# A change to a kernel

A Trainium2 kernel in raw Bass. Each change is traced through the code before it is run; then its result is given, and at the end why.

## The inputs

From the reference program:

~~~python
D_MODEL = 1024
BATCH = 1
SEQ = 256
DEPTH = 1
D_MIX = D_MODEL
CONV_WIDTH = D_MIX // 2
CONV_GROUPS = 8
CONV_K = 3
GLA_WIDTH = D_MIX - CONV_WIDTH
GLA_HEADS = 4
GLA_DV = GLA_WIDTH // GLA_HEADS
GLA_DK = GLA_DV // 2
GLA_RANK = 16
GLA_NORMALIZER = 16.0
GLA_CHUNK = 64
N_EXPERTS = 32
TOP_K = 4
D_FF = D_MODEL
SWIGLU_LIMIT = 7.0
SWIGLU_ALPHA = 1.702
MOE_BLOCK = 256
RMS_EPS = 1e-5
D_IN = 3 * CONV_WIDTH + 2 * GLA_HEADS * GLA_DK + 2 * GLA_WIDTH + GLA_RANK
kernel_name = "hybrid_conv_gla_moe_block"
_drawn_inputs = setup_inputs
def setup_inputs(seed: int = 0) -> dict:
    key = jax.random.key(seed)
    ks = jax.random.split(key, 17)
    f32 = jnp.float32
    def nrm(k, shape, scale):
        return jax.random.normal(k, shape, f32) * scale
    return {
        "x": nrm(ks[0], (BATCH, SEQ, D_MODEL), 1.0),
        "norm_mix_g": 1.0 + nrm(ks[1], (DEPTH, D_MODEL), 0.02),
        "w_in": nrm(ks[2], (DEPTH, D_MODEL, D_IN), D_MODEL ** -0.5),
        "conv_w": nrm(ks[3], (DEPTH, CONV_K, CONV_WIDTH), CONV_K ** -0.5),
        "w_gk_up": nrm(ks[4], (DEPTH, GLA_RANK, GLA_HEADS * GLA_DK), GLA_RANK ** -0.5),
        "b_gk_up": nrm(ks[5], (DEPTH, GLA_HEADS * GLA_DK), 0.1),
        "gla_norm_g": 1.0 + nrm(ks[6], (DEPTH, GLA_DV), 0.02),
        "w_out": nrm(ks[7], (DEPTH, D_MIX, D_MODEL), D_MIX ** -0.5),
        "norm_ffn_g": 1.0 + nrm(ks[8], (DEPTH, D_MODEL), 0.02),
        "w_router": nrm(ks[9], (DEPTH, D_MODEL, N_EXPERTS), D_MODEL ** -0.5),
        "b_router": nrm(ks[10], (DEPTH, N_EXPERTS), 0.01),
        "w_gate_up": nrm(ks[11], (DEPTH, N_EXPERTS, D_MODEL, 2 * D_FF), D_MODEL ** -0.5),
        "b_gate_up": nrm(ks[12], (DEPTH, N_EXPERTS, 2 * D_FF), 0.02),
        "w_down": nrm(ks[13], (DEPTH, N_EXPERTS, D_FF, D_MODEL), D_FF ** -0.5),
        "b_down": nrm(ks[14], (DEPTH, N_EXPERTS, D_MODEL), 0.02),
        "norm_final_g": 1.0 + nrm(ks[15], (D_MODEL,), 0.02),
    }
def setup_inputs(seed=0):
    import zlib
    import numpy as np
    out = dict(_drawn_inputs(seed))
    spreads = {}
    factors = {'gla_norm_g': 3.248,
     'b_router': 2.917,
     'b_gate_up': 6.225,
     'b_down': 7.204,
     'norm_final_g': 2.868}
    for name, (base, spread) in spreads.items():
        noise = np.random.default_rng([zlib.crc32(name.encode()), seed]).standard_normal(out[name].shape)
        drawn = base * np.exp(spread * noise) if base else spread * noise
        out[name] = jnp.asarray(drawn.astype(out[name].dtype))
    for name, factor in factors.items():
        out[name] = (out[name] * factor).astype(out[name].dtype)
    return out
~~~

## The kernel

This version passes the check below. Parts that the changes do not touch are left out, as marked.

~~~python
import numpy as np
import concourse.bass as bass
from concourse import mybir
from contextlib import ExitStack
P = 128
D = 1024
T = 256
TT = T // P
KT = D // P
CONV = 512
CT = CONV // P
TAPS = 3
HEADS = 4
# ... lines 14 to 16 left out
CH = 64
# ... lines 18 to 20 left out
E = 32
TOP = 4
# ... lines 23 to 25 left out
EPS = 1e-5
SLOTS = 64
BLOCKS = T // SLOTS
EXTRA = T * TOP // SLOTS
TABLE = E + 2 * EXTRA
SPLITS = P // E
assert SPLITS == 4
COL_BGK, COL_GLA, COL_CONV, COL_FFN, COL_MIX = 0, 2, 3, 3 + TAPS * CT, 3 + TAPS * CT + KT
NCOLS = COL_MIX + KT
# ... lines 35 to 40 stand in the diff
ITEM_CHUNKS = 6
HALF = 512
# ... lines 43 to 58 left out
def build(nc, x, cols_in, w_in, w_gk_down, w_gk_up, w_out, w_router, b_router, w_gate_up, b_gate_up, w_down, b_down, norm_final_g, out):
# ... lines 60 to 64 left out
    AX = mybir.AxisListType
    ds = bass.ds
# ... lines 67 to 69 left out
    with ctx:
        def sem(name):
            return ctx.enter_context(nc.semaphore(name))
        def at(name, shape, offset, dt=f32):
            return nc.alloc_sbuf_tensor_at(name, shape, dt, offset=LOW + offset)
        def row(names, offset, limit):
            made = []
            for name, shape, dt in names:
                made.append(at(name, shape, offset, dt))
                offset += -(-4 * int(np.prod(shape[1:])) // 32) * 32
            assert offset <= limit, (names[0][0], offset, limit)
            return made
# ... lines 82 to 84 left out
        xs = at("x_sb", [P, TT, D], 0)
        y_t = at("y_t", [P, KT, T], 8192)
        gu_sb, x_t, p_row, p_gate = row((("gu_sb", [P, 2, HALF], f32), ("x_t", [P, KT, SLOTS], f32),
                                         ("p_row", [P, TT, SLOTS], f32), ("p_gate", [P, TT, P], f32)), 8192, 16384)
        x_row = at("x_row", [P, HALF], 8192)
        z = at("z", [P, HALF], 8192 + 2048)
        gates4 = at("gates4", [P, TT, SPLITS, E], 8192 + 2048)
        gates_t = at("gates_t", [P, TT, P], 8192 + 3072)
# ... lines 93 to 106 stand in the diff
             ("hot", [E, BLOCKS - 1, EXTRA], f32), ("n_f", [1, BLOCKS - 1], f32)), 20480, KEPT)
        gk, la, lb, e_neg, e_rem, k_rem, reset, wgk, gkl = row((
            ("gk", [P, PAIRS, T], f32), ("la", [P, PAIRS, T], f32), ("lb", [P, PAIRS, T], f32),
            ("e_neg", [P, PAIRS, T], f32), ("e_rem", [P, PAIRS, T], f32), ("k_rem", [P, PAIRS, T], f32),
# ... lines 111 to 118 left out
        v_row, state, sc = row((
            ("v_row", [P, TT, HEADS * DV], f32), ("state", [P, NCH - 1, PAIRS, 2, DV], f32),
            ("sc", [P, TT, HEADS, P], f32)), slot_at(8), slot_at(9))
        g_t, sil, conv, u_t = row((
# ... lines 123 to 132 stand in the diff
        slot1x = at("slot1x", [P, BLOCKS, P], slot_at(SPARE[0]) + 12288)
        bank = [ctx.enter_context(nc.psum_tensor(f"bank{i}", [P, 512], f32)) for i in range(8)]
# ... lines 135 to 140 left out
        s_gfin = sem("g_final_loaded")
        s_slot = [sem(f"slot{i}_loaded") for i in range(RING)]
# ... lines 143 to 154 stand in the diff
        s_trA = sem("transposed_kept_act")
        s_trD = sem("transposed_kept_dve")
# ... lines 157 to 178 left out
        s_op = sem("out_projected")
        s_x2 = sem("x2_ready")
        s_lg = sem("logits_ready")
# ... lines 182 to 187 stand in the diff
        s_hot = sem("hot_ready")
        s_tab = sem("table_summed")
        s_items = sem("items_ready")
        s_table = sem("table_ready")
# ... lines 192 to 197 stand in the diff
        s_xT = sem("x_turned")
        s_xt = sem("x_t_ready")
# ... lines 200 to 215 left out
        s_out = sem("out_stored")
        s_dve = sem("dve_step")
# ... lines 218 to 224 stand in the diff
            return ring[mix_slot(c)][:, :].rearrange("p (k n) -> p k n", k=k)
        def weights(it, j):
# ... lines 227 to 229 left out
        def _(sp):
            for t in range(TT):
                sp.dma_start(xs[:, t, :], x_v[:, t, :]).then_inc(s_x[t], 16)
            for c in range(MIX_CHUNKS):
                if c >= MIX_SLOTS:
                    sp.wait_ge(s_used, c - MIX_SLOTS + 1)
                src = w_in[c] if c < WO else w_out[c - WO]
                sp.dma_start(ring[mix_slot(c)][:, :], src).then_inc(s_slot[mix_slot(c)], 16)
            def load(it, j, e):
                if isinstance(e, int):
                    src = w_gate_up[e, j] if j < 4 else w_down[e, j - 4]
                else:
                    src = (w_gate_up[ds(e, 1), j] if j < 4 else w_down[ds(e, 1), j - 4]).rearrange("e p n -> p (e n)")
                sp.dma_start(ring[expert_slot(it, j)][:, :], src).then_inc(s_slot[expert_slot(it, j)], 16)
# ... lines 244 to 285 left out
        def _(pool):
            steps = [0]
            def link(ins):
                steps[0] += 1
                ins.then_inc(s_pool, 1)
                pool.wait_ge(s_pool, steps[0])
# ... lines 292 to 317 left out
            pool.iota(table_f[:, 0:E], pattern=[[1, E]], base=0,
                      channel_multiplier=0, allow_small_or_imprecise_dtypes=True).then_inc(s_const, 1)
# ... lines 320 to 323 left out
            pool.wait_ge(s_used, MIX_CHUNKS + LAST + ITEM_CHUNKS - RING + 1)
# ... lines 325 to 327 left out
        def _(act_e):
            act_e.preload_act_table_set("natural_log_exp_and_others")
            act_e.dma_start(cols[:, :], cols_in).then_inc(s_cols, 16)
            act_e.dma_start(wgk[:, :, :], w_gk_down.rearrange("p (k r) -> p k r", k=KT)).then_inc(s_small, 16)
            act_e.dma_start(wgu[:, :, :], w_gk_up[0].rearrange("r (a p) -> r a p", p=P)).then_inc(s_small, 16)
# ... lines 333 to 349 stand in the diff
                for k in range(2 * i, 2 * i + 2):
                    c = slice((k % 2) * T, (k % 2 + 1) * T)
                    ins = act_e.activation(h_t[:, k, :], bank[i][:, c], ACT.Copy, scale=cols[:, COL_MIX + k:COL_MIX + k + 1])
                ins.then_inc(s_trA, 1)
            act_e.dma_start(wr[:, :, :], w_router.rearrange("p (k n) -> p k n", k=KT)).then_inc(s_late, 16)
            act_e.dma_start(br_bc[:, :], b_router.partition_broadcast(P)[:, 0, :]).then_inc(s_late, 16)
# ... lines 356 to 359 left out
            def keep(n):
                what, i = PROJ[n]
                src = bank[n % 4]
# ... lines 363 to 380 left out
            act_e.activation(la[:, :, :], lb[:, :, :], ACT.Ln, bias=one_c[:, 0:1]).then_inc(s_ln, 1)
            keep(3)
            act_e.wait_ge(s_cs, 1)
            act_e.activation(e_pos[:, :, :], lb[:, :, :], ACT.Exp, scale=1.0 / NORMALIZER).then_inc(s_ex, 1)
            act_e.activation(e_neg[:, :, :], lb[:, :, :], ACT.Exp, scale=-1.0 / NORMALIZER).then_inc(s_ex, 1)
            act_e.activation(e_rem[:, :, :], gk[:, :, :], ACT.Exp, scale=1.0 / NORMALIZER).then_inc(s_ex, 1)
# ... lines 387 to 389 left out
            act_e.activation(sil[:, :, :], g_t[:, :, :], ACT.Exp, scale=-1.0).then_inc(s_sg, 1)
            for n in range(7, 9):
                keep(n)
            for i in range(2):
                act_e.wait_ge(s_o, i + 1)
                act_e.activation(o_sq[:, 2 * i:2 * i + 2, :], bank[(7, 4)[i]][:, :].rearrange("p (a t) -> p a t", a=2),
                                 ACT.Square).then_inc(s_osq, 1)
            for i in range(2):
                act_e.wait_ge(s_ms, i + 1)
                o = o_r[:, 2 * i:2 * i + 2, :]
                act_e.activation(o, bank[5 + i][:, :].rearrange("p (a t) -> p a t", a=2), ACT.Ln,
# ... lines 401 to 421 stand in the diff
            def keep_gathered(it):
                act_e.wait_ge(s_xg, it + 1)
                act_e.copy(x_row[:, :], bank[3][:, :]).then_inc(s_xr, 1)
            def evacuate(it, following):
                def keep_gate_up(h):
                    act_e.wait_ge(s_used, it * ITEM_CHUNKS + (MIX_CHUNKS + 2 * h + 2))
                    act_e.copy(gu_sb[:, h, :], bank[h][:, :]).then_inc(s_guk, 1)
                def sigmoid(h):
                    act_e.wait_ge(s_gl, it * 2 + (h + 1))
                    act_e.activation(g_sig[:, :, :], g_lim[:, :, :], ACT.Sigmoid, scale=ALPHA).then_inc(s_sig, 1)
                act_e.wait_ge(s_pt, it + 1)
                act_e.copy(p_t[:, :], bank[3][:, 0:T]).then_inc(s_ptk, 1)
# ... lines 434 to 442 left out
                act_e.copy(z[:, :], bank[0][:, :]).then_inc(s_z, 1)
            keep_gathered(0)
            for it in range(E):
                if it == 2:
                    act_e.wait_ge(s_items, 1)
# ... lines 448 to 452 left out
                    evacuate(it, None)
            act_e.preload_act_table_set("natural_log_exp_and_others")
# ... lines 455 to 461 stand in the diff
            def link(ins):
# ... lines 463 to 484 stand in the diff
                dve.wait_ge(s_tr, i + 1)
                for k in range(2 * i, 2 * i + 2):
                    c = slice((k % 2) * T, (k % 2 + 1) * T)
                    ins = dve.tensor_scalar(h_t[:, k, :], bank[i][:, c], cols[:, COL_MIX + k:COL_MIX + k + 1], None, ALU.mult)
                ins.then_inc(s_trD, 1)
# ... lines 490 to 493 left out
            dve.wait_ge(s_const, 2)
# ... lines 495 to 498 left out
            link(dve.tensor_tensor_scan(out=lb[:, :, :].rearrange("p a t -> p (a t)"),
                                        data0=reset[:, :, :].rearrange("p a t -> p (a t)"),
                                        data1=la[:, :, :].rearrange("p a t -> p (a t)"),
                                        initial=0.0, op0=ALU.mult, op1=ALU.add))
# ... lines 503 to 518 left out
            def keep_scores(t):
                dve.wait_ge(s_sc, t + 1)
                src = bank[5 + t][:, :].rearrange("p (h c) -> p h c", h=HEADS)
# ... lines 522 to 524 left out
            for n in range(NCH - 1):
                dve.wait_ge(s_kv, n + 1)
                kv = bank[(6, 7, 4)[n]][:, :].rearrange("p (a b v) -> p a b v", a=PAIRS, b=2)
                for b in range(2):
# ... lines 529 to 531 left out
                    else:
                        for a in range(PAIRS):
                            last = (n + 1) * CH - 1
# ... lines 535 to 546 left out
            for i in range(2):
# ... lines 548 to 551 left out
                for j in range(TAPS):
                    for c in range(2 * i, 2 * i + 2):
                        w = cols[:, COL_CONV + j * CT + c:COL_CONV + j * CT + c + 1]
                        src = u_pad[:, c, j:j + T]
# ... lines 556 to 561 left out
            for i in range(2):
# ... lines 563 to 566 left out
                dve.tensor_tensor(y_t[:, CT + 2 * i:CT + 2 * i + 2, :], o_r[:, r, :], sil[:, r, :],
                                  ALU.mult).then_inc(s_ygla, 1)
            for i in range(2):
                r = slice(2 * i, 2 * i + 2)
                dve.wait_ge(s_pj, 12 + i)
                dve.tensor_tensor(y_t[:, r, :], two_tiles(11 + i), conv[:, r, :], ALU.mult).then_inc(s_yconv, 1)
            dve.wait_ge(s_late, 16 * 2)
# ... lines 574 to 613 stand in the diff
            link(dve.reciprocal(ngt[:, :], ngt[:, :]))
# ... lines 615 to 624 stand in the diff
                ins.then_inc(s_p, 1)
            def keep_turned(it):
                dve.wait_ge(s_xT, it + 1)
                g = cols[:, COL_FFN:COL_FFN + KT].rearrange("p (a f s) -> p a f s", a=2, s=1)
# ... lines 629 to 642 stand in the diff
                for a in range(b):
                    link(dve.tensor_tensor(place[:, b:b + 1], place[:, b:b + 1], bank[7][0:E, tot + a:tot + a + 1], ALU.add))
            link(dve.scalar_tensor_tensor(out=place[:, :], in0=place[:, :], scalar=1.0, in1=more[:, :],
                                          op0=ALU.add, op1=ALU.mult))
# ... lines 647 to 653 stand in the diff
            for a in range(2):
# ... lines 655 to 658 left out
            def activate(it, e, following):
                def biased(h):
                    dve.wait_ge(s_gu, it * 2 + (h + 1))
                    dve.tensor_tensor(gu_b[:, :, :, :],
                                      bank[2][:, :].rearrange("p (f a s) -> p a f s", a=2, f=4),
                                      bias_t[:, :, 4 * h:4 * h + 4, ds(e, 1)]
                                      .broadcast_to([P, 2, 4, SLOTS]), ALU.add).then_inc(s_gur, 1)
# ... lines 666 to 669 left out
                def multiplied(h):
                    dve.wait_ge(s_ul, it * 2 + (h + 1))
                    dve.wait_ge(s_gl, it * 2 + (h + 1))
                    dve.scalar_tensor_tensor(out=u_lim[:, :, :], in0=u_lim[:, :, :], scalar=1.0,
                                             in1=g_lim[:, :, :], op0=ALU.add, op1=ALU.mult).then_inc(s_um, 1)
                def activated(h):
                    dve.wait_ge(s_sig, it * 2 + (h + 1))
                    dve.wait_ge(s_um, it * 2 + (h + 1))
# ... lines 678 to 684 stand in the diff
                    multiplied(h)
                    activated(h)
                if following is not None:
# ... lines 688 to 692 left out
            with dve.If(n > E):
                dve.wait_ge(s_slot1x, 1)
                with dve.Fori(E, n) as it:
                    e = dve.value_load(table[0:1, ds(it, 1)], min_val=0, max_val=E - 1)
# ... lines 697 to 703 stand in the diff
            for t in range(TT):
                for nn in range(2):
                    dve.wait_ge(s_y, 4 * (E - 1) + (2 * t + nn + 1))
# ... lines 707 to 713 stand in the diff
                                         in1=g_bc[:, :], op0=ALU.mult, op1=ALU.mult).then_inc(s_fin, 1)
        @block.tensor
        def _(pe):
            mm = nc.tensor.matmul
            pe.wait_ge(s_const, 1)
            for t in range(TT):
                pe.wait_ge(s_h, t + 1)
                for k in range(KT):
                    ins = nc.tensor.transpose(bank[k // 2][:, (k % 2) * T + t * P:(k % 2) * T + (t + 1) * P],
                                              h_row[:, t, k * P:(k + 1) * P], ident[:, :])
                    if t == TT - 1 and k % 2 == 1:
                        ins.then_inc(s_tr, 1)
            pe.wait_ge(s_trA, 2)
            pe.wait_ge(s_trD, 2)
# ... lines 728 to 789 left out
            for i in range(2):
                dst = bank[(7, 4)[i]]
                for h in range(2 * i, 2 * i + 2):
                    for t in range(TT):
                        c0 = (h % 2) * T + t * P
                        mm(dst[:, c0:c0 + P], v_row[:, t, h * DV:(h + 1) * DV], sc[:, t, h, :], start=True, stop=False)
                        for n in range(2 * t, 2 * t + 2):
                            if n == 0:
                                continue
                            c1 = c0 + CH * (n % 2)
# ... lines 800 to 804 left out
            for i in range(2):
                pe.wait_ge(s_osq, i + 1)
                pe.wait_ge(s_sck, 2 * (i + 1))
                mm(bank[5 + i][:, :], ones[:, :], o_sq[:, 2 * i:2 * i + 2, :].rearrange("p a t -> p (a t)"),
                   start=True, stop=True).then_inc(s_ms, 1)
# ... lines 810 to 883 stand in the diff
                        ins = mm(bank[7][0:1, 128 + a * EXTRA:128 + (a + 1) * EXTRA],
# ... lines 885 to 890 stand in the diff
                for t in range(TT):
                    for nn in range(2):
                        i = 2 * t + nn
                        ins = mm(y_ps[t][nn][:, :], gates_t[i * E:(i + 1) * E, t, :], bdn[i * E:(i + 1) * E, :],
                                 start=True, stop=True, tile_position=(i * E, 0))
                ins.then_inc(s_mixed, 1)
            def products(it, following):
                def gate_up(j, ks):
                    h = j // 2
                    w = weights(it, j)
                    if 0 in ks:
                        pe.wait_ge(s_slot[expert_slot(it, j)], expert_loaded(it, j))
                    for kk in ks:
                        k = 4 * (j % 2) + kk
                        for a in range(2):
                            ins = mm(bank[h][a * SLOTS:(a + 1) * SLOTS, :], x_t[:, k, :], w[:, kk, a, :],
                                     start=k == 0, stop=k == KT - 1)
                    if 3 in ks:
                        ins.then_inc(s_used, 1)
                def down(j, ks):
# ... lines 911 to 918 left out
                    if k == KT - 1:
                        ins.then_inc(s_dn, 1)
                        pe.wait_ge(s_dn, it + 1)
                        pe.sem_inc(s_used, 1)
                    elif 3 in ks:
                        ins.then_inc(s_used, 1)
                def turn(h):
# ... lines 926 to 928 left out
                    for f in range(4):
                        ins = nc.tensor.transpose(bank[2][:, f * P:(f + 1) * P], gu_sb[:, h, f * P:(f + 1) * P], ident[:, :])
# ... lines 931 to 943 stand in the diff
                pe.wait_ge(s_av, it * 2 + 1)
# ... lines 945 to 947 left out
                if following is not None:
                    pe.wait_ge(s_p, following + 1)
# ... lines 950 to 961 left out
            for it in range(E):
                if it == 2:
                    pe.wait_ge(s_items, 1)
# ... lines 965 to 1007 left out
~~~

## The check

Each version is built for the chip and then run in the instruction-level simulator with its race detector on. The run must end, and the outputs must be finite and agree with the reference within bounds. A version can fail by a data race, a semaphore race, a deadlock, NaN or inf, wrong values, a read of memory that it has not written, or a refusal by the build. The simulator fills memory that was never written with NaN and refuses most reads of bytes that still belong to an earlier tile.

## Change 1, to the kernel above

~~~diff
--- before.py
+++ after.py
@@ -35,6 +35,7 @@
 CHUNK = 4096
 SLOT_BYTES = 4 * CHUNK
 RING = 11
+BIG = 3.0e38
 MIX_CHUNKS = 8
 MIX_SLOTS = 6
 QK, VV, GG, UU, CC, BB, WO = range(7)
@@ -93,14 +94,14 @@
         act, gu_b = row((("act", [P, F // P, SLOTS], f32), ("gu_b", [P, 2, 4, SLOTS], f32)), 16384, 20480)
         bdn = at("bdn", [P, HALF], 16384)
         (p_t, g_lim, u_lim, g_sig, bias_t, ident, ones, before, slot1, gates, rank1, chosen, table, table_f,
-         cols, ss, var, lnv, rstd, tmp2, eps_c, one_c, n_items, cnt, more, block_c, boff_c, exp_c, place, extra1,
+         cols, ss, ss3, rest, root, var, lnv, rstd, tmp2, eps_c, one_c, n_items, cnt, more, block_c, boff_c, exp_c, place, extra1,
          hot, n_f) = row((
              ("p_t", [P, T], f32), ("g_lim", [P, 4, SLOTS], f32), ("u_lim", [P, 4, SLOTS], f32),
              ("g_sig", [P, 4, SLOTS], f32), ("bias_t", [P, 2, F // P, E], f32), ("ident", [P, P], f32),
              ("ones", [P, P], f32), ("before", [P, P], f32), ("slot1", [P, P], f32), ("gates", [P, TT, E], f32),
              ("rank1", [P, TT, E], f32), ("chosen", [P, TT, E], f32), ("table", [1, 2 * TABLE], i32),
              ("table_f", [1, 2 * TABLE], f32), ("cols", [P, NCOLS], f32), ("ss", [P, TT], f32),
-             ("var", [P, TT], f32), ("lnv", [P, TT], f32), ("rstd", [P, TT], f32), ("tmp2", [P, TT], f32),
+             ("ss3", [P, 3], f32), ("rest", [P, 2], f32), ("root", [P, TT], f32), ("var", [P, TT], f32), ("lnv", [P, TT], f32), ("rstd", [P, TT], f32), ("tmp2", [P, TT], f32),
              ("eps_c", [P, 1], f32), ("one_c", [P, 1], f32), ("n_items", [1, 2], i32), ("cnt", [E, 1], f32),
              ("more", [E, BLOCKS - 1], f32), ("block_c", [E, BLOCKS - 1], f32), ("boff_c", [E, BLOCKS - 1], f32),
              ("exp_c", [E, 1], f32), ("place", [E, BLOCKS - 1], f32), ("extra1", [E, EXTRA], f32),
@@ -123,10 +124,10 @@
             ("g_t", [P, HEADS, T], f32), ("sil", [P, HEADS, T], f32), ("conv", [P, CT, T], f32),
             ("u_t", [P, CT, T], f32)), slot_at(9), slot_at(10))
         h_row = at("h_row", [P, TT, D], slot_at(9))
-        h_t, u_pad, wr, wr_g, br_bc, lg, gt, eq, cum, ex, lmax, ngt = row((
+        h_t, u_pad, wr, wr_g, br_bc, lg, left, ex, lmax, four, ngt = row((
             ("h_t", [P, KT, T], f32), ("u_pad", [P, CT, T + TAPS - 1], f32), ("wr", [P, KT, E], f32),
-            ("wr_g", [P, KT, E], f32), ("br_bc", [P, E], f32), ("lg", [P, TT, E], f32), ("gt", [P, TT, E], f32),
-            ("eq", [P, TT, E], f32), ("cum", [P, TT, E], f32), ("ex", [P, TT, E], f32), ("lmax", [P, TT, 8], f32),
+            ("wr_g", [P, KT, E], f32), ("br_bc", [P, E], f32), ("lg", [P, TT, E], f32), ("left", [P, TT, E], f32),
+            ("ex", [P, TT, E], f32), ("lmax", [P, TT, 8], f32), ("four", [P, TT, 8], f32),
             ("ngt", [P, TT], f32)), slot_at(10), slot_at(11))
         y_out = at("y_out", [P, TT, D], slot_at(SPARE[0]))
         g_bc = at("g_bc", [P, D], slot_at(SPARE[0]) + 8192)
@@ -143,12 +144,12 @@
         s_used = sem("chunk_used")
         s_const = sem("consts_ready")
         s_ss = sem("squares_summed")
-        s_var = sem("variance_ready")
+        s_rest = sem("known_squares_ready")
         s_rs = sem("rsqrt_ready")
         s_lv = sem("log_variance_ready")
         s_sp = sem("softplus_step")
         s_ol = sem("o_log_ready")
-        s_rr = sem("rsqrt_refined")
+        s_rstd = sem("rstd_ready")
         s_wr = sem("router_weights_scaled")
         s_h = sem("h_ready")
         s_tr = sem("transposed")
@@ -182,6 +183,7 @@
         s_lgk = sem("logits_less_max")
         s_le = sem("logits_exp")
         s_cho = sem("chosen_ready")
+        s_rk = sem("ranked")
         s_cnt = sem("counted")
         s_more = sem("more_ready")
         s_pref = sem("prefix_ready")
@@ -192,6 +194,7 @@
         s_gt = sem("gates_transposed")
         s_gtk = sem("gates_t_ready")
         s_mixed = sem("router_space_free")
+        s_p0 = sem("first_p_row_ready")
         s_p = sem("p_row_ready")
         s_xg = sem("x_gathered")
         s_xr = sem("x_row_ready")
@@ -218,7 +221,8 @@
         s_pool = sem("pool_step")
         PROJ = [(QK, 0), (QK, 1), ("gk", 0), (VV, 0), (VV, 1), (GG, 0), (GG, 1),
                 (UU, 0), (UU, 1), (CC, 0), (CC, 1), (BB, 0), (BB, 1)]
-        OUT_BANK = (5, 6, 1, 2)
+        OUT_BANK = (5, 6, 1, 2, 7)
+        TURN_BANK = ((0, 3), (0, 6))
         def two_tiles(n):
             return bank[n % 4][:, :].rearrange("p (a t) -> p a t", a=2)
         def chunk_view(c, k):
@@ -333,17 +337,19 @@
             act_e.wait_ge(s_const, 1)
             def square_sum(t, junk):
                 act_e.activation(junk, xs[:, t, :], ACT.Square, accum_out=ss[:, t:t + 1]).then_inc(s_ss, 1)
-            def rsqrt(norm, t):
-                n = norm * TT + t
-                act_e.wait_ge(s_var, n + 1)
-                act_e.activation(lnv[:, t:t + 1], var[:, t:t + 1], ACT.Ln).then_inc(s_lv, 1)
-                act_e.wait_ge(s_lv, n + 1)
-                act_e.activation(rstd[:, t:t + 1], lnv[:, t:t + 1], ACT.Exp, scale=-0.5).then_inc(s_rs, 1)
+            roots = [0]
+            def rsqrt(t, total, plus):
+                roots[0] += 1
+                c = slice(t, t + 1)
+                act_e.activation(lnv[:, c], total, ACT.Ln, scale=1.0 / D, bias=plus).then_inc(s_lv, 1)
+                act_e.wait_ge(s_lv, roots[0])
+                act_e.activation(root[:, c], lnv[:, c], ACT.Exp, scale=-0.5).then_inc(s_rs, 1)
             for t in range(TT):
                 act_e.wait_ge(s_x[t], 16)
                 square_sum(t, h_row[:, t, :])
             for t in range(TT):
-                rsqrt(0, t)
+                act_e.wait_ge(s_ss, t + 1)
+                rsqrt(t, ss[:, t:t + 1], eps_c[:, 0:1])
             act_e.wait_ge(s_cols, 16)
             for i in (0, 2):
                 act_e.wait_ge(s_tr, i + 1)
@@ -401,21 +407,28 @@
                                  scale=1.0 / DV, bias=eps_c[:, 0:1]).then_inc(s_ol, 1)
                 act_e.wait_ge(s_ol, i + 1)
                 act_e.activation(o, o, ACT.Exp, scale=-0.5).then_inc(s_or, 1)
-            for t in range(TT):
-                act_e.wait_ge(s_x2, 2 * (t + 1))
-                if t == 0:
-                    square_sum(t, h_t[:, :, P:T])
-                else:
-                    act_e.wait_ge(s_op, 4)
-                    square_sum(t, y_t[:, 0:CT, :])
-                if t == 0:
-                    rsqrt(1, t)
-                for i in (0, 1):
-                    act_e.wait_ge(s_tr, 4 + 2 * t + i + 1)
-                    act_e.copy(h_t[:, 4 * i:4 * i + 4, t * P:(t + 1) * P],
-                               bank[(0, 3)[i]][:, :].rearrange("p (a t) -> p a t", a=4)).then_inc(s_trA, 1)
-                if t == 1:
-                    rsqrt(1, t)
+            def keep_x2(n, t, k0, k1, dst_bank):
+                act_e.wait_ge(s_tr, 4 + n + 1)
+                c0 = k0 % 4 * P
+                act_e.copy(h_t[:, k0:k1, t * P:(t + 1) * P],
+                           dst_bank[:, c0:c0 + (k1 - k0) * P].rearrange("p (a t) -> p a t", t=P)).then_inc(s_trA, 1)
+            def square_part(i, c0, c1, junk):
+                act_e.wait_ge(s_x2, 2 + i + 1)
+                act_e.activation(junk, xs[:, 1, c0:c1], ACT.Square, accum_out=ss3[:, i:i + 1]).then_inc(s_ss, 1)
+            act_e.wait_ge(s_x2, 2)
+            square_sum(0, h_t[:, :, P:T])
+            act_e.wait_ge(s_ss, TT + 1)
+            rsqrt(0, ss[:, 0:1], eps_c[:, 0:1])
+            keep_x2(0, 0, 0, 4, bank[0])
+            keep_x2(1, 0, 4, 8, bank[3])
+            square_part(0, 0, 512, h_t[:, 4:8, P:T])
+            keep_x2(2, 1, 0, 4, bank[0])
+            square_part(1, 512, 768, p_t[:, :])
+            keep_x2(3, 1, 4, 6, bank[6])
+            square_part(2, 768, 1024, p_t[:, :])
+            act_e.wait_ge(s_rest, 1)
+            act_e.wait_ge(s_ss, TT + 4)
+            rsqrt(1, ss3[:, 2:3], rest[:, 0:1])
             act_e.wait_ge(s_lgk, 1)
             act_e.activation(ex[:, :, :], ex[:, :, :], ACT.Exp).then_inc(s_le, 1)
             act_e.preload_act_table_set("sigmoid_and_others")
@@ -455,7 +468,8 @@
             for t in range(TT):
                 act_e.wait_ge(s_x3, TT + t + 1)
                 square_sum(t, y_out[:, t, :])
-                rsqrt(2, t)
+                act_e.wait_ge(s_ss, TT + 4 + t + 1)
+                rsqrt(t, ss[:, t:t + 1], eps_c[:, 0:1])
         @block.vector
         def _(dve):
             steps = [0]
@@ -463,22 +477,22 @@
                 steps[0] += 1
                 ins.then_inc(s_dve, 1)
                 dve.wait_ge(s_dve, steps[0])
-            def rstd_of(norm, t):
-                n = norm * TT + t
+            made = [0]
+            def rstd_of(t, total, plus):
                 c = slice(t, t + 1)
-                dve.wait_ge(s_ss, n + 1)
-                dve.tensor_scalar(var[:, c], ss[:, c], 1.0 / D, EPS, ALU.mult, ALU.add).then_inc(s_var, 1)
-                dve.wait_ge(s_rs, n + 1)
-                dve.tensor_tensor(tmp2[:, c], rstd[:, c], rstd[:, c], ALU.mult).then_inc(s_rr, 1)
-                dve.wait_ge(s_rr, 4 * n + 1)
-                dve.tensor_tensor(tmp2[:, c], tmp2[:, c], var[:, c], ALU.mult).then_inc(s_rr, 1)
-                dve.wait_ge(s_rr, 4 * n + 2)
-                dve.tensor_scalar(tmp2[:, c], tmp2[:, c], -0.5, 1.5, ALU.mult, ALU.add).then_inc(s_rr, 1)
-                dve.wait_ge(s_rr, 4 * n + 3)
-                dve.tensor_tensor(rstd[:, c], rstd[:, c], tmp2[:, c], ALU.mult).then_inc(s_rr, 1)
-                dve.wait_ge(s_rr, 4 * n + 4)
-            for t in range(TT):
-                rstd_of(0, t)
+                dve.tensor_scalar(var[:, c], total, -0.5 / D, plus, ALU.mult, ALU.add).then_inc(s_rstd, 1)
+                dve.wait_ge(s_rs, made[0] // 3 + 1)
+                dve.wait_ge(s_rstd, made[0] + 1)
+                dve.scalar_tensor_tensor(out=tmp2[:, c], in0=root[:, c], scalar=root[:, c], in1=var[:, c],
+                                         op0=ALU.mult, op1=ALU.mult).then_inc(s_rstd, 1)
+                dve.wait_ge(s_rstd, made[0] + 2)
+                dve.scalar_tensor_tensor(out=rstd[:, c], in0=tmp2[:, c], scalar=1.5, in1=root[:, c],
+                                         op0=ALU.add, op1=ALU.mult).then_inc(s_rstd, 1)
+                dve.wait_ge(s_rstd, made[0] + 3)
+                made[0] += 3
+            for t in range(TT):
+                dve.wait_ge(s_ss, t + 1)
+                rstd_of(t, ss[:, t:t + 1], -0.5 * EPS)
                 dve.tensor_scalar(h_row[:, t, :], xs[:, t, :], rstd[:, t:t + 1], None, ALU.mult).then_inc(s_h, 1)
             dve.wait_ge(s_cols, 16)
             for i in (1, 3):
@@ -574,40 +588,48 @@
             dve.tensor_tensor(wr_g[:, :, :], wr[:, :, :],
                               cols[:, COL_FFN:COL_FFN + KT].rearrange("p (k a) -> p k a", a=1).broadcast_to([P, KT, E]),
                               ALU.mult).then_inc(s_wr, 1)
-            for t in range(TT):
-                for n in range(2):
-                    dve.wait_ge(s_op, 2 * t + n + 1)
-                    dve.tensor_tensor(xs[:, t, n * 512:(n + 1) * 512], xs[:, t, n * 512:(n + 1) * 512],
-                                      bank[OUT_BANK[2 * t + n]][:, :], ALU.add).then_inc(s_x2, 1)
-                rstd_of(1, t)
+            def add_out(n, t, c0, c1, src):
+                dve.wait_ge(s_op, n + 1)
+                dve.tensor_tensor(xs[:, t, c0:c1], xs[:, t, c0:c1], src, ALU.add).then_inc(s_x2, 1)
+            def choose(t):
+                link(dve.scalar_tensor_tensor(out=lg[:, t, :], in0=bank[4][:, t * E:(t + 1) * E], scalar=rstd[:, t:t + 1],
+                                              in1=br_bc[:, :], op0=ALU.mult, op1=ALU.add))
+                link(dve.max(out=lmax[:, t, :], in_=lg[:, t, :]))
+                link(dve.tensor_copy(four[:, t, 0:TOP], lmax[:, t, 0:TOP]))
+                link(dve.match_replace(out=left[:, t, :], in_to_replace=four[:, t, :], in_values=lg[:, t, :], imm_value=-BIG))
+                dve.tensor_tensor(chosen[:, t, :], left[:, t, :], lg[:, t, :], ALU.not_equal).then_inc(s_cho, 1)
+            def rank_and_place(t):
+                dve.wait_ge(s_rk, t + 1)
+                link(dve.scalar_tensor_tensor(out=rank1[:, t, :], in0=bank[5][:, t * E:(t + 1) * E], scalar=1.0,
+                                              in1=chosen[:, t, :], op0=ALU.add, op1=ALU.mult))
+                dve.tensor_scalar(p_row[:, t, :], slot1[:, 0:SLOTS], rank1[:, t, 0:1], rstd[:, t:t + 1],
+                                  ALU.is_equal, ALU.mult).then_inc(s_p0, 1)
+            dve.memset(four[:, :, TOP:8], BIG)
+            add_out(0, 0, 0, 512, bank[OUT_BANK[0]][:, :])
+            add_out(1, 0, 512, 1024, bank[OUT_BANK[1]][:, :])
+            dve.wait_ge(s_ss, TT + 1)
+            rstd_of(0, ss[:, 0:1], -0.5 * EPS)
+            add_out(2, 1, 0, 512, bank[OUT_BANK[2]][:, :])
             dve.wait_ge(s_lg, 1)
-            for t in range(TT):
-                ins = dve.scalar_tensor_tensor(out=lg[:, t, :], in0=bank[4][:, t * E:(t + 1) * E], scalar=rstd[:, t:t + 1],
-                                               in1=br_bc[:, :], op0=ALU.mult, op1=ALU.add)
-            link(ins)
-            for t in range(TT):
-                ins = dve.max(out=lmax[:, t, :], in_=lg[:, t, :])
-            link(ins)
-            dve.tensor_tensor(ex[:, :, :], lg[:, :, :], lmax[:, :, 0:1].broadcast_to([P, TT, E]),
-                              ALU.subtract).then_inc(s_lgk, 1)
-            fourth = lmax[:, :, TOP - 1:TOP].broadcast_to([P, TT, E])
-            dve.tensor_tensor(gt[:, :, :], lg[:, :, :], fourth, ALU.is_gt)
-            link(dve.tensor_tensor(eq[:, :, :], lg[:, :, :], fourth, ALU.is_equal))
-            dve.tensor_reduce(ngt[:, :], gt[:, :, :], AX.X, ALU.add)
-            for t in range(TT):
-                ins = dve.tensor_tensor_scan(out=cum[:, t, :], data0=ones[:, 0:E], data1=eq[:, t, :], initial=0.0,
-                                             op0=ALU.mult, op1=ALU.add)
-            link(ins)
-            for t in range(TT):
-                ins = dve.tensor_scalar(cum[:, t, :], cum[:, t, :], ngt[:, t:t + 1], float(TOP), ALU.add, ALU.is_le)
-            link(ins)
-            link(dve.tensor_tensor(eq[:, :, :], eq[:, :, :], cum[:, :, :], ALU.mult))
-            dve.tensor_tensor(chosen[:, :, :], eq[:, :, :], gt[:, :, :], ALU.add).then_inc(s_cho, 1)
-            dve.wait_ge(s_cnt, 1)
-            link(dve.tensor_copy(cnt[:, :], bank[5][0:E, 2 * E:2 * E + 1]))
-            dve.tensor_scalar(more[:, :], block_c[:, :], cnt[:, 0:1], None, ALU.is_lt).then_inc(s_more, 1)
-            link(dve.scalar_tensor_tensor(out=rank1[:, :, :], in0=bank[5][:, 0:TT * E].rearrange("p (t e) -> p t e", t=TT),
-                                          scalar=1.0, in1=chosen[:, :, :], op0=ALU.add, op1=ALU.mult))
+            choose(0)
+            add_out(3, 1, 512, 768, bank[OUT_BANK[3]][:, 0:256])
+            dve.wait_ge(s_const, 3)
+            rank_and_place(0)
+            dve.wait_ge(s_ss, TT + 3)
+            link(dve.tensor_tensor(rest[:, 1:2], ss3[:, 0:1], ss3[:, 1:2], ALU.add))
+            link(dve.tensor_scalar(rest[:, 0:1], rest[:, 1:2], 1.0 / D, EPS, ALU.mult, ALU.add))
+            dve.tensor_scalar(rest[:, 1:2], rest[:, 0:1], -0.5, None, ALU.mult).then_inc(s_rest, 1)
+            dve.wait_ge(s_rest, 1)
+            add_out(4, 1, 768, 1024, bank[OUT_BANK[4]][:, 0:256])
+            dve.wait_ge(s_tr, 4 + 5)
+            dve.tensor_copy(h_t[:, 6:8, P:T], bank[6][:, 2 * P:4 * P].rearrange("p (a t) -> p a t", a=2)).then_inc(s_trD, 1)
+            dve.wait_ge(s_ss, TT + 4)
+            rstd_of(1, ss3[:, 2:3], rest[:, 1:2])
+            dve.wait_ge(s_lg, 2)
+            choose(1)
+            rank_and_place(1)
+            link(dve.tensor_tensor(ex[:, :, :], lg[:, :, :], lmax[:, :, 0:1].broadcast_to([P, TT, E]), ALU.subtract))
+            dve.sem_inc(s_lgk, 1)
             dve.wait_ge(s_le, 1)
             link(dve.tensor_tensor(ex[:, :, :], ex[:, :, :], chosen[:, :, :], ALU.mult))
             link(dve.tensor_reduce(ngt[:, :], ex[:, :, :], AX.X, ALU.add))
@@ -615,10 +637,11 @@
             dve.tensor_tensor(gates[:, :, :], ex[:, :, :],
                               ngt[:, :].rearrange("p (t a) -> p t a", a=1).broadcast_to([P, TT, E]), ALU.mult).then_inc(s_gtk, 1)
             dve.wait_ge(s_gtk, 1)
-            def place_slots(e, slots, slots2):
+            def place_rows(e, slots):
                 for t in range(TT):
                     dve.tensor_scalar(p_row[:, t, :], slots, rank1[:, t, ds(e, 1)], rstd[:, t:t + 1],
                                       ALU.is_equal, ALU.mult)
+            def place_gates(e, slots2):
                 for t in range(TT):
                     ins = dve.tensor_scalar(p_gate[:, t, :], slots2, rank1[:, t, ds(e, 1)],
                                             gates[:, t, ds(e, 1)], ALU.is_equal, ALU.mult)
@@ -629,14 +652,16 @@
                 dve.tensor_tensor(x_t[:, :, :].rearrange("p (a f) s -> p a f s", a=2),
                                   bank[3][:, :].rearrange("p (f a s) -> p a f s", f=4, a=2),
                                   g.broadcast_to([P, 2, 4, SLOTS]), ALU.mult).then_inc(s_xt, 1)
-            dve.wait_ge(s_const, 3)
-            place_slots(0, slot1[:, 0:SLOTS], slot1[:, :])
+            keep_turned(0)
+            place_gates(0, slot1[:, :])
             dve.tensor_copy(gates4[:, :, :, :], gates[:, :, :].rearrange("p t (a e) -> p t a e", a=1)
                             .broadcast_to([P, TT, SPLITS, E])).then_inc(s_gtk, 1)
+            dve.wait_ge(s_cnt, 1)
+            link(dve.tensor_copy(cnt[:, :], bank[7][0:E, 256:257]))
+            dve.tensor_scalar(more[:, :], block_c[:, :], cnt[:, 0:1], None, ALU.is_lt).then_inc(s_more, 1)
             dve.wait_ge(s_pref, 1)
             link(dve.tensor_reduce(n_f[0:1, 0:1], bank[7][0:1, 64:64 + BLOCKS - 1], AX.X, ALU.add))
             dve.tensor_scalar(n_items[0:1, 0:1], n_f[0:1, 0:1], float(E), None, ALU.add).then_inc(s_items, 1)
-            dve.tensor_scalar(n_items[0:1, 1:2], n_f[0:1, 0:1], float(E - 1), None, ALU.add).then_inc(s_items, 1)
             link(dve.tensor_copy(place[:, :], bank[7][0:E, 0:BLOCKS - 1]))
             tot = BLOCKS - 1
             for b in range(1, BLOCKS - 1):
@@ -647,7 +672,6 @@
             for b in range(BLOCKS - 1):
                 ins = dve.tensor_scalar(hot[:, b, :], extra1[:, :], place[:, b:b + 1], None, ALU.is_equal)
             ins.then_inc(s_hot, 1)
-            keep_turned(0)
             dve.wait_ge(s_gt, 1)
             dve.tensor_copy(gates_t[:, :, :], bank[6][:, 0:T].rearrange("e (t p) -> e t p", t=TT)).then_inc(s_gtk, 1)
             dve.wait_ge(s_tab, 1)
@@ -678,7 +702,8 @@
                     dve.tensor_tensor(act[:, 4 * h:4 * h + 4, :], g_sig[:, :, :], u_lim[:, :, :], ALU.mult).then_inc(s_av, 1)
                 if following is not None:
                     dve.wait_ge(s_pt, it + 1)
-                    place_slots(following, slot1[:, 0:SLOTS], slot1[:, :])
+                    place_rows(following, slot1[:, 0:SLOTS])
+                    place_gates(following, slot1[:, :])
                 for h in range(2):
                     biased(h)
                     limited(h)
@@ -697,7 +722,8 @@
                     b = dve.value_load(table[0:1, ds(it + TABLE, 1)], min_val=0, max_val=(BLOCKS - 1) * P)
                     s1 = slot1x[:, :, :].rearrange("p b s -> p (b s)")
                     dve.wait_ge(s_pt, it)
-                    place_slots(e, s1[:, ds(b, SLOTS)], s1[:, ds(b, P)])
+                    place_rows(e, s1[:, ds(b, SLOTS)])
+                    place_gates(e, s1[:, ds(b, P)])
                     keep_turned(it)
                     activate(it, e, None)
                     dve.wait_ge(s_y, it * 4 + 4)
@@ -707,7 +733,8 @@
                     c = slice(nn * 512, (nn + 1) * 512)
                     dve.tensor_tensor(xs[:, t, c], xs[:, t, c], y_ps[t][nn][:, :], ALU.add).then_inc(s_x3, 1)
             for t in range(TT):
-                rstd_of(2, t)
+                dve.wait_ge(s_ss, TT + 4 + t + 1)
+                rstd_of(t, ss[:, t:t + 1], -0.5 * EPS)
                 if t == 0:
                     dve.wait_ge(s_gfin, 16)
                 dve.scalar_tensor_tensor(out=y_out[:, t, :], in0=xs[:, t, :], scalar=rstd[:, t:t + 1],
@@ -810,74 +837,95 @@
             project(11)
             project(12)
             pe.wait_ge(s_ygla, 2)
-            def out_project(t, n):
+            def out_project(t, n, c0, c1, js, last):
                 w = chunk_view(WO + n, KT)
                 if t == 0:
                     pe.wait_ge(s_slot[mix_slot(WO + n)], 32)
-                for j, k in enumerate(list(range(CT, KT)) + list(range(CT))):
+                ks = list(range(CT, KT)) + list(range(CT))
+                for j in js:
+                    k = ks[j]
                     if t == 0 and n == 0 and k in (0, 2):
                         pe.wait_ge(s_yconv, k // 2 + 1)
-                    ins = mm(bank[OUT_BANK[2 * t + n]][:, :], y_t[:, k, t * P:(t + 1) * P], w[:, k, :],
+                    ins = mm(bank[OUT_BANK[2 * t + n + (c0 > 0)]][:, 0:c1 - c0], y_t[:, k, t * P:(t + 1) * P], w[:, k, c0:c1],
                              start=j == 0, stop=j == KT - 1)
-                ins.then_inc(s_op, 1)
-            def transpose_x(t):
-                pe.wait_ge(s_x2, 2 * (t + 1))
-                pe.wait_ge(s_trA, 2 + 2 * t)
-                for i in range(2):
-                    for k in range(4):
-                        ins = nc.tensor.transpose(bank[(0, 3)[i]][:, k * P:(k + 1) * P],
-                                                  xs[:, t, (4 * i + k) * P:(4 * i + k + 1) * P], ident[:, :])
-                    ins.then_inc(s_tr, 1)
-            def logits(t):
-                pe.wait_ge(s_trA, 2 + 2 * (t + 1))
-                for k in range(KT):
+                if last:
+                    ins.then_inc(s_op, 1)
+            def transpose_x(t, k0, k1, ready):
+                pe.wait_ge(s_x2, ready)
+                for k in range(k0, k1):
+                    ins = nc.tensor.transpose(bank[TURN_BANK[t][k // 4]][:, k % 4 * P:(k % 4 + 1) * P],
+                                              xs[:, t, k * P:(k + 1) * P], ident[:, :])
+                ins.then_inc(s_tr, 1)
+            def logits(t, k0, k1):
+                for k in range(k0, k1):
                     ins = mm(bank[4][:, t * E:(t + 1) * E], h_t[:, k, t * P:(t + 1) * P], wr_g[:, k, :],
                              start=k == 0, stop=k == KT - 1)
-                return ins
-            out_project(0, 0)
-            out_project(0, 1)
-            out_project(1, 0)
-            transpose_x(0)
-            out_project(1, 1)
+                if k1 == KT:
+                    ins.then_inc(s_lg, 1)
+            def gather(ts=range(TT)):
+                for t in ts:
+                    for a in range(2):
+                        ins = mm(bank[3][a * SLOTS:(a + 1) * SLOTS, :], p_row[:, t, :], xs[:, t, a * HALF:(a + 1) * HALF],
+                                 start=t == 0, stop=t == TT - 1)
+                if TT - 1 in ts:
+                    ins.then_inc(s_xg, 1)
+            every = range(KT)
+            out_project(0, 0, 0, 512, every, True)
+            out_project(0, 1, 0, 512, every, True)
+            out_project(1, 0, 0, 512, range(0, 4), False)
+            pe.wait_ge(s_trA, 2)
+            transpose_x(0, 0, 4, 1)
+            transpose_x(0, 4, 8, 2)
+            out_project(1, 0, 0, 512, range(4, KT), True)
             pe.wait_ge(s_wr, 1)
-            logits(0)
-            pe.wait_ge(s_op, 4)
-            pe.sem_inc(s_used, 2)
-            transpose_x(1)
-            logits(1).then_inc(s_lg, 1)
+            pe.wait_ge(s_trA, 4)
+            logits(0, 0, KT)
+            out_project(1, 1, 0, 256, every, True)
+            transpose_x(1, 0, 4, 3)
             pe.wait_ge(s_cho, 1)
             pe.wait_ge(s_const, 3)
             mm(bank[5][:, 0:E], before[:, :], chosen[:, 0, :], start=True, stop=True)
-            mm(bank[5][:, E:2 * E], before[:, :], chosen[:, 1, :], start=True, stop=False)
-            mm(bank[5][:, E:2 * E], ones[:, :], chosen[:, 0, :], start=False, stop=True)
-            for t in range(TT):
-                ins = mm(bank[5][0:E, 2 * E:2 * E + 1], chosen[:, t, :], ones[:, 0:1], start=t == 0, stop=t == TT - 1)
+            mm(bank[5][:, E:2 * E], ones[:, :], chosen[:, 0, :], start=True, stop=False).then_inc(s_rk, 1)
+            pe.wait_ge(s_trA, 5)
+            logits(1, 0, 4)
+            out_project(1, 1, 256, 512, range(0, 3), False)
+            transpose_x(1, 4, 6, 4)
+            out_project(1, 1, 256, 512, range(3, 6), False)
+            pe.wait_ge(s_p0, 1)
+            gather([0])
+            pe.wait_ge(s_trA, 6)
+            logits(1, 4, 6)
+            out_project(1, 1, 256, 512, range(6, KT), True)
+            pe.wait_ge(s_op, 5)
+            pe.sem_inc(s_used, 2)
+            transpose_x(1, 6, 8, 5)
+            pe.wait_ge(s_trD, 3)
+            logits(1, 6, 8)
+            pe.wait_ge(s_cho, 2)
+            mm(bank[5][:, E:2 * E], before[:, :], chosen[:, 1, :], start=False, stop=True).then_inc(s_rk, 1)
+            for t in range(TT):
+                ins = mm(bank[7][0:E, 256:257], chosen[:, t, :], ones[:, 0:1], start=t == 0, stop=t == TT - 1)
             ins.then_inc(s_cnt, 1)
-            def gather():
-                for t in range(TT):
-                    for a in range(2):
-                        ins = mm(bank[3][a * SLOTS:(a + 1) * SLOTS, :], p_row[:, t, :], xs[:, t, a * HALF:(a + 1) * HALF],
-                                 start=t == 0, stop=t == TT - 1)
-                ins.then_inc(s_xg, 1)
+            pe.wait_ge(s_p0, 2)
+            gather([1])
+            nb = BLOCKS - 1
             def turn_gathered(it):
                 pe.wait_ge(s_xr, it + 1)
                 for f in range(4):
                     ins = nc.tensor.transpose(bank[3][:, f * P:(f + 1) * P], x_row[:, f * P:(f + 1) * P], ident[:, :])
                 ins.then_inc(s_xT, 1)
-            pe.wait_ge(s_p, 1)
-            gather()
-            pe.wait_ge(s_more, 1)
-            nb = BLOCKS - 1
-            mm(bank[7][0:E, 0:nb], before[0:E, 0:E], more[:, :], start=True, stop=True)
-            mm(bank[7][0:E, nb:2 * nb], ones[0:E, 0:E], more[:, :], start=True, stop=True)
-            mm(bank[7][0:1, 64:64 + nb], ones[0:E, 0:1], more[:, :], start=True, stop=True).then_inc(s_pref, 1)
-            pe.wait_ge(s_gtk, 2)
-            for t in range(TT):
-                ins = nc.tensor.transpose(bank[6][:, t * P:(t + 1) * P],
-                                          gates4[:, t, :, :].rearrange("p a e -> p (a e)"), ident[:, :])
-            ins.then_inc(s_gt, 1)
             turn_gathered(0)
-            def start_sums():
+            def count_extras():
+                pe.wait_ge(s_gtk, 2)
+                for t in range(TT):
+                    ins = nc.tensor.transpose(bank[6][:, t * P:(t + 1) * P],
+                                              gates4[:, t, :, :].rearrange("p a e -> p (a e)"), ident[:, :])
+                ins.then_inc(s_gt, 1)
+                pe.wait_ge(s_more, 1)
+                mm(bank[7][0:E, 0:nb], before[0:E, 0:E], more[:, :], start=True, stop=True)
+                mm(bank[7][0:E, nb:2 * nb], ones[0:E, 0:E], more[:, :], start=True, stop=True)
+                mm(bank[7][0:1, 64:64 + nb], ones[0:E, 0:1], more[:, :], start=True, stop=True).then_inc(s_pref, 1)
+            def fill_table():
                 pe.wait_ge(s_hot, 1)
                 for a in range(2):
                     for b in range(nb):
@@ -885,6 +933,7 @@
                                  exp_c[:, 0:1] if a == 0 else boff_c[:, b:b + 1], hot[:, b, :],
                                  start=b == 0, stop=b == nb - 1)
                 ins.then_inc(s_tab, 1)
+            def start_sums():
                 pe.wait_ge(s_gtk, 3)
                 pe.wait_ge(s_bias, 16 * (1 + SPLITS))
                 pe.wait_ge(s_table, 1)
@@ -931,13 +980,18 @@
                     ins.then_inc(s_gu, 1)
                 pe.wait_ge(s_xt, it + 1)
                 gate_up(0, range(4))
+                pe.wait_ge(s_p, it + 1)
                 for t in range(TT):
                     ins = nc.tensor.transpose(bank[3][:, t * P:(t + 1) * P], p_gate[:, t, :], ident[:, :])
                 ins.then_inc(s_pt, 1)
                 if following == 1:
+                    count_extras()
+                gate_up(1, range(4))
+                if following == 1:
+                    fill_table()
+                gate_up(2, range(0, 2))
+                if following == 1:
                     start_sums()
-                gate_up(1, range(4))
-                gate_up(2, range(0, 2))
                 turn(0)
                 gate_up(2, range(2, 4))
                 gate_up(3, range(4))
~~~

### Trace

1. Hunks, in order.
- `BIG`; new kept buffers `ss3`, `rest`, `root`; slot-10 row swaps `gt, eq, cum` for `left, four`.
- Semaphores `s_rest`, `s_rstd`, `s_rk`, `s_p0` added; `s_var`, `s_rr` gone; `OUT_BANK` gains bank 7; `TURN_BANK` = (0,3),(0,6).
- ACT: `rsqrt` takes its sum directly; `keep_x2`, `square_part` use `h_t`, `p_t`, `ss3`.
- DVE: new `rstd_of`, `add_out`, `choose`, `rank_and_place`; `place_slots` is split; count moves to bank 7; one `n_items` write goes.
- PE: split `out_project`, `transpose_x`, `logits`, `gather`; `count_extras`, `fill_table`, `start_sums` run inside item 0.

2. Space. The three new names round to 32 bytes each, 96 in all. The kept row summed: p_t to g_sig 4096, bias_t 2048, four squares 2048, gates/rank1/chosen 768, tables 1024, cols 128, then 736 of small ones: 10848. With 96 it ends at 20480 + 10944 = 31424. `KEPT` is left out, so the limit cannot be compared. The slot-10 row shrinks: 768 bytes of gt, eq, cum become 256 + 64.

3. Normalization. `var` = -0.5(ss/D + EPS), `tmp2` = root²·var, `rstd` = (tmp2 + 1.5)·root: one Newton step, correct. `s_rs` is awaited at `made[0] // 3 + 1`: 1, 2, 3, 4, 5, 6; ACT calls `rsqrt` six times in the same t order. `s_rstd` waits are made+1, +2, +3. For t=1 in the middle, `rest[:,0]` = (part0+part1)/D + EPS and `rest[:,1]` = -0.5 of it; both uses match. `rest[:,1]` is first a temporary, but the link after its reader closes that overwrite. `eps_c` is now read right after `act_e.wait_ge(s_const, 1)`. Its writer is left out.

4. `s_ss` counts: 2 initially, 3 for row 0, 4, 5, 6 for the parts, 7, 8 finally. Waits TT+1=3, TT+3=5, TT+4=6, TT+4+t+1=7, 8 match.

5. Projection. `s_op` goes 1 (bank 5), 2 (bank 6), 3 (bank 1), 4 (bank 2, columns 0:256), 5 (bank 7, 0:256). Index `2*t+n+(c0>0)` gives 3 then 4. `add_out` n=0..4 reads exactly those, and `s_x2` becomes 1..5. Bank 7 held attention output; `pe.wait_ge(s_ygla, 2)` follows its consumers. Interrupted groups (bank 1 at j=4, bank 7 at j=3 and 6) have no other start in their own bank.

6. Turning. `s_tr` is 4, then 5, 6, 7, 8, 9. ACT waits 5, 6, 7, 8; DVE waits 9. `s_trA` is 2, then 3, 4, 5, 6; PE waits 4 before reusing bank 0, 5 before logits(1,0,4), 6 before writing columns 256:512 of bank 6. Does ACT's read of bank 6 collide with that write? No, by the wait for 6. DVE's copy raises `s_trD` to 3, awaited by PE.

7. Junk writes. `square_part(0)` dirties `h_t[:,4:8,P:T]`. DVE writes tiles 6:8 after `s_ss` ≥ 5, so the junk has landed. ACT's tiles 4:6 follow `s_tr` 8, which PE issues after `s_trA` 5, from an ACT instruction behind the junk one. The Trainium skill states that ScalarE's queue is strict FIFO. The second `p_t` junk waits `s_x2` 5, which DVE gives after seeing `s_ss` 5. Ordered.

8. Is `p_row` written while `y_t` is still read? `p_row` starts at 8192+4096+2048 = 14336, which is 6144 into `y_t`, k=6, bytes 0:512, i.e. `y_t[:,6,0:128]`. Only t=0 products read those; `add_out(1)` awaited `s_op` 2. The remaining t=1 products read `y_t[:,6,128:256]`, from 14848, where `p_gate` begins; `place_gates(0)` runs after `s_lg` 2, past `s_op` 5. No overlap in time.

9. Choice. `four` is top four plus four copies of BIG, absent from the logits; replacing one occurrence per entry marks exactly four, ties included. -BIG differs from every logit. The unlinked memset of `four` precedes DVE instructions whose completions are awaited (`s_rstd`, `s_dve`) before `match_replace`; the in-order engine covers it.

10. Rank and logits banks. Bank 4: `choose(0)` reads columns 0:32; PE writes columns 32:64 only after `s_cho` 1. Bank 5: PE starts columns E:2E with ones·chosen0, then DVE reads columns 0:E after `s_rk` 1. The later addition waits `s_cho` 2, behind that DVE read. Could a start in between clear the bits? The Trainium skill says `first_mm` clears the whole bank's bits over the written quadrants; no other start hits bank 5 between. Bank 3 likewise carries gather([0]) to gather([1]) with no start between, its earlier ACT read covered by `s_trA` 4. Within gather the two halves write partitions 0:64 and 64:128, disjoint quadrants.

11. Deadlock walk. PE: `s_x2` 1, 2, `s_trA` 4, `s_x2` 3 need DVE's first adds and ACT's square sum, root and copies for row 0. `s_cho` 1 needs `s_lg` 1, already issued. DVE's `add_out(3)` needs `s_op` 4, given before PE blocks on `s_cho`; `s_rk` 1 follows. `s_p0` 1 follows without later PE work. `s_rest` needs `s_ss` 5, ACT's part(1) on `s_x2` 4 and `keep_x2(2)` on `s_tr` 7: both given. Then `s_op` 5, `s_x2` 5, `s_tr` 9, `s_trD` 3, `s_lg` 2, `s_cho` 2, `s_rk` 2, `s_p0` 2. No cycle.

12. Item 0. PE: `s_xr`, turn, `s_xt`, gate_up(0), `s_p` 1 (from `place_gates(0)`), `s_pt`, then `s_gtk` 2, `s_more`. DVE reaches those after `keep_turned(0)` with `s_cnt` given. `s_pref` then `s_hot`, gates_t on `s_gt`, `s_tab` from `fill_table`, then start_sums on `s_gtk` 3. Order agrees. `s_mixed` now rises after half of gate_up(2); a loader waiting on it for chunks 1 or 2 would cycle, but the SP lines are left out.

13. Overlays. `gates4` 10240:11264 and `gates_t` 11264:12288 lie in `gu_sb[:,1]`, written after gate_up(3), behind start_sums on PE. `x_row` lies in `gu_sb[:,0]`, written after gate_up(1), behind turn_gathered(0). `bdn` shares `act`, written only after turn(0), behind start_sums. Bank 7: the count is copied before `s_more`; prefixes are read before `s_hot`.

14. Removed `n_items[0:1,1:2]` and its increment: printed waits are for 1. Other readers are left out.

15. Weighing. No printed line yields a fault. The riskiest new access is `p_row` over `y_t` during unfinished products, closed by `add_out(1)`'s wait on `s_op` 2 and disjoint byte ranges. Unseen: KEPT, `s_mixed` and `n_items` users. The forecast is a pass.

Verdict before the run: it passes the check (chance of passing: 80 in 100).

### Result

The version passed the check.

## Why change 1 passed

A near version failed with a data race:

~~~text
PsumBankConflict: PSUM bank conflict (core 0): DVE READ(bank5) and the earlier PE WRITE(bank5) both use PSUM bank 5, partitions 0-31, and nothing orders them: the earlier instruction is PE instruction #296 and engine DVE is only synchronized with PE instructions through #295.
Prior Instruction I-2950 :  PE Matmult out=[dt.float32@bank5_set+32:[[512, 128], [1, 32]]] in=[dt.float32@chosen_84_set:[[64, 128], [1, 32]], dt.float32@ones_79_set:[[128, 128], [1, 128]]] start_tensor_calc=True stop_tensor_calc=False tile_size=(128, 128) tile_position=(0, 0) 
[cut]
~~~

From that version to this one:

~~~diff
--- before.py
+++ after.py
@@ -222,5 +222,5 @@
         PROJ = [(QK, 0), (QK, 1), ("gk", 0), (VV, 0), (VV, 1), (GG, 0), (GG, 1),
                 (UU, 0), (UU, 1), (CC, 0), (CC, 1), (BB, 0), (BB, 1)]
-        OUT_BANK = (5, 6, 1, 2)
+        OUT_BANK = (5, 6, 1, 2, 7)
         TURN_BANK = ((0, 3), (0, 6))
         def two_tiles(n):
@@ -424,7 +424,7 @@
             square_part(0, 0, 512, h_t[:, 4:8, P:T])
             keep_x2(2, 1, 0, 4, bank[0])
-            square_part(1, 512, 768, bank[7][:, 0:256])
+            square_part(1, 512, 768, p_t[:, :])
             keep_x2(3, 1, 4, 6, bank[6])
-            square_part(2, 768, 1024, bank[7][:, 256:512])
+            square_part(2, 768, 1024, p_t[:, :])
             act_e.wait_ge(s_rest, 1)
             act_e.wait_ge(s_ss, TT + 4)
@@ -621,5 +621,5 @@
             dve.tensor_scalar(rest[:, 1:2], rest[:, 0:1], -0.5, None, ALU.mult).then_inc(s_rest, 1)
             dve.wait_ge(s_rest, 1)
-            add_out(4, 1, 768, 1024, bank[OUT_BANK[3]][:, 256:512])
+            add_out(4, 1, 768, 1024, bank[OUT_BANK[4]][:, 0:256])
             dve.wait_ge(s_tr, 4 + 5)
             dve.tensor_copy(h_t[:, 6:8, P:T], bank[6][:, 2 * P:4 * P].rearrange("p (a t) -> p a t", a=2)).then_inc(s_trD, 1)
@@ -658,5 +658,5 @@
                             .broadcast_to([P, TT, SPLITS, E])).then_inc(s_gtk, 1)
             dve.wait_ge(s_cnt, 1)
-            link(dve.tensor_copy(cnt[:, :], bank[5][0:E, 2 * E:2 * E + 1]))
+            link(dve.tensor_copy(cnt[:, :], bank[7][0:E, 256:257]))
             dve.tensor_scalar(more[:, :], block_c[:, :], cnt[:, 0:1], None, ALU.is_lt).then_inc(s_more, 1)
             dve.wait_ge(s_pref, 1)
@@ -847,5 +847,5 @@
                     if t == 0 and n == 0 and k in (0, 2):
                         pe.wait_ge(s_yconv, k // 2 + 1)
-                    ins = mm(bank[OUT_BANK[2 * t + n]][:, c0:c1], y_t[:, k, t * P:(t + 1) * P], w[:, k, c0:c1],
+                    ins = mm(bank[OUT_BANK[2 * t + n + (c0 > 0)]][:, 0:c1 - c0], y_t[:, k, t * P:(t + 1) * P], w[:, k, c0:c1],
                              start=j == 0, stop=j == KT - 1)
                 if last:
@@ -885,6 +885,6 @@
             pe.wait_ge(s_cho, 1)
             pe.wait_ge(s_const, 3)
-            mm(bank[5][:, 0:E], before[:, :], chosen[:, 0, :], start=True, stop=True).then_inc(s_rk, 1)
-            mm(bank[5][:, E:2 * E], ones[:, :], chosen[:, 0, :], start=True, stop=False)
+            mm(bank[5][:, 0:E], before[:, :], chosen[:, 0, :], start=True, stop=True)
+            mm(bank[5][:, E:2 * E], ones[:, :], chosen[:, 0, :], start=True, stop=False).then_inc(s_rk, 1)
             pe.wait_ge(s_trA, 5)
             logits(1, 0, 4)
@@ -905,5 +905,5 @@
             mm(bank[5][:, E:2 * E], before[:, :], chosen[:, 1, :], start=False, stop=True).then_inc(s_rk, 1)
             for t in range(TT):
-                ins = mm(bank[5][0:E, 2 * E:2 * E + 1], chosen[:, t, :], ones[:, 0:1], start=t == 0, stop=t == TT - 1)
+                ins = mm(bank[7][0:E, 256:257], chosen[:, t, :], ones[:, 0:1], start=t == 0, stop=t == TT - 1)
             ins.then_inc(s_cnt, 1)
             pe.wait_ge(s_p0, 2)
~~~

The place most likely to break is bank 5, shared by the rank sums of both token tiles. PE issues `before`·chosen0 into columns 0:32, then `ones`·chosen0 into columns 32:64. DVE reads columns 0:32 in `rank_and_place(0)` after `dve.wait_ge(s_rk, t + 1)`. Disjoint columns do not help: the PSUM page puts the hazard at bank × 32-partition quadrant.

Here `.then_inc(s_rk, 1)` sits on the `ones` product, the last PE write to bank 5 before that read. PE's next write there stands behind `pe.wait_ge(s_cho, 2)`, which DVE raises in `choose(1)`, after the linked rank read.

In the near version the increment sat on the `before` product, one matmul earlier. Its message names exactly the next one: a write at `bank5_set+32` from `chosen` and `ones`, start True, stop False, PE #296, with DVE "only synchronized with PE instructions through #295". Moving the increment orders that pair.

The near version differs in other lines too: the count in bank 5, squares dumped in bank 7, and both halves of the split projection in bank 2. The message names none of these. Had bank 2 stayed shared, PE's `out_project(1, 1, 256, 512, ...)` could likely meet DVE's `add_out(3)` read; `OUT_BANK[4]` = 7 separates them. Not run on its own.

On a chip. No chip run of this version is shown, and a pass in the simulator leaves that open.

The trace in hindsight. Step 10 decided it, with "DVE reads columns 0:E after `s_rk` 1" and the later addition behind `s_cho` 2; it did not spell out that the increment must sit on the second matmul, or the bank rule. Step 5 names banks 2 and 7 but leaves the collision this split avoids unsaid.

Step 2 holds: "96 in all" and "20480 + 10944 = 31424" are both right. `row` rounds each size with `-(-4 * n // 32) * 32`, a positive ceiling to a multiple of 32 bytes, so ss3, rest and root give 96. The four squares (ident, ones, before, slot1) at 512 bytes make 2048, p_t to g_sig 1024 + 3·1024 = 4096, and `table` pair 2·4·2·TABLE with TABLE 64 is 1024, cols 3+12+8+8 = 31 columns, 128.

To carry over. When a matmul is placed after one whose semaphore releases a reader of the same PSUM bank, check that the increment sits on the last write to that bank and quadrant before the read, even if the columns differ.
